# A change to a kernel

A Trainium2 kernel in Tile for eight cores. Each change is traced through the code before it is run; then its result is given, and at the end why.

## The inputs

From the reference program:

~~~python
D_MODEL = 1024
BATCH = 1
SEQ = 512
DEPTH = 1
CHUNK = 64
Q_BLOCK = 128
FOX_HEADS = 6
FOX_HEAD_DIM = 64
FOX_WIDTH = FOX_HEADS * FOX_HEAD_DIM
FOX_FORGET_BIAS_MEAN = 3.0
HGRN_HEADS = 4
HGRN_KEY_DIM = 128
HGRN_VAL_DIM = 96
HGRN_KEY_WIDTH = HGRN_HEADS * HGRN_KEY_DIM
HGRN_VAL_WIDTH = HGRN_HEADS * HGRN_VAL_DIM
CONV_CH = 256
CONV_WIDTH = 31
N_BRANCH = 3
BRANCH_WIDTH = FOX_WIDTH + HGRN_VAL_WIDTH + CONV_CH
D_FF = 2816
FFN_CONV_WIDTH = 3
EPS = 1e-6
IN_SIZES = (FOX_WIDTH, FOX_WIDTH, FOX_WIDTH, FOX_HEADS,
            HGRN_KEY_WIDTH, HGRN_KEY_WIDTH, HGRN_VAL_WIDTH, HGRN_VAL_WIDTH,
            CONV_CH, CONV_CH, N_BRANCH * D_MODEL)
IN_WIDTH = sum(IN_SIZES)
IN_SPLITS = tuple(int(v) for v in np.cumsum(IN_SIZES)[:-1])
kernel_name = "hybrid_fox_hgrn2_conformer_gated_trunk"
_first_inputs = setup_float32
_narrow_inputs = setup_float32
~~~

The reference program's inputs, by name, type and shape, before any split over the cores:

~~~text
x: bfloat16 [1, 512, 1024]
norm_mix_g: bfloat16 [1, 1024]
w_in: bfloat16 [1, 1024, 6534]
fox_forget_b: bfloat16 [1, 6]
fox_q_norm_g: bfloat16 [1, 64]
fox_k_norm_g: bfloat16 [1, 64]
hgrn_lb_logits: bfloat16 [1, 512]
hgrn_out_norm_g: bfloat16 [1, 96]
conv_dw_w: bfloat16 [1, 31, 256]
conv_dw_b: bfloat16 [1, 256]
conv_norm_g: bfloat16 [1, 256]
conv_norm_b: bfloat16 [1, 256]
gate_b: bfloat16 [1, 3072]
w_branch: bfloat16 [1, 1024, 1024]
w_out: bfloat16 [1, 1024, 1024]
norm_ffn_g: bfloat16 [1, 1024]
w_up: bfloat16 [1, 1024, 5632]
ffn_dw_w: bfloat16 [1, 3, 2816]
ffn_dw_b: bfloat16 [1, 2816]
w_down: bfloat16 [1, 2816, 1024]
~~~

## The kernel

This version passes the check below. Parts that the changes do not touch are left out, as marked.

~~~python
from contextlib import ExitStack
import numpy as np
import ml_dtypes
from concourse import mybir, bass
AF = mybir.ActivationFunctionType
ALU = mybir.AluOpType
AX = mybir.AxisListType
BF = mybir.dt.bfloat16
F32 = mybir.dt.float32
G = [list(range(8))]
EPS = 1e-6
PSUM = bass.MemoryType.PSUM
def input_shard_spec():
    return {}
def _consts():
    r = np.arange(128)
    u, t = r[:, None], r[None, :]
    ident = (u == t).astype(np.float32)
    dl, mk = [], []
    for h in (64, 32, 16, 8, 4, 2, 1):
        mid = (t // (2 * h)) * (2 * h) + h
        right = t >= mid
        dl.append(np.where(right, (u >= mid) & (u <= t), (u > t) & (u < mid)))
        mk.append((u // (2 * h) == t // (2 * h)) & (u % (2 * h) < h) & (t % (2 * h) >= h))
    dl.append(u <= t)
    mk.append(u == t)
    suf = u > t
    ones = np.ones((128, 128))
    neg = np.where(t > u, -1e30, 0.0)
    bd = np.tile(np.eye(32), (4, 1))
    a = np.concatenate([ident, suf, ones, neg, bd] + dl, 1).astype(ml_dtypes.bfloat16)
    m = np.concatenate(mk, 1).astype(ml_dtypes.bfloat16)
    f = np.concatenate([(u <= t), ones], 1).astype(np.float32)
    flags = np.zeros((8, 128), np.float32)
    flags[1::2] = 1.0
    return a, m, f, flags
def kernel(tc, ins, outs):
    nc = tc.nc
    out = outs[0]
    pid = nc.partition_id()
# ... lines 41 to 46 stand in the diff
    d_a = nc.inline_tensor(ca_, name="const_a")
    d_m = nc.inline_tensor(cm_, name="const_m")
    d_f = nc.inline_tensor(cf_, name="const_f")
    d_fl = nc.inline_tensor(cfl_, name="const_fl")
    V, S, T, P = nc.vector, nc.scalar, nc.tensor, nc.gpsimd
    def rsq(o, i, eps):
        S.activation(o, i, AF.Ln, bias=eps)
        S.activation(o, o, AF.Exp, scale=-0.5)
    def sig_log(o, x, e):
        S.activation(e, x, AF.Abs)
        S.activation(e, e, AF.Exp, scale=-1.0)
        S.activation(e, e, AF.Ln, bias=1.0)
        V.scalar_tensor_tensor(o, x, 0.0, e, ALU.min, ALU.subtract)
    def tt(o, a, b, op):
        return V.tensor_tensor(o, a, b, op)
    with tc.sbuf_pool(name="main", bufs=1) as sb:
        def tl(shape, dt, name, tag=None, bufs=1):
            return sb.tile(shape, dt, name=name, tag=tag or name, bufs=bufs)
        gsend, grecv = tl([128, 8, 192], BF, "gsend"), tl([128, 8, 192], BF, "grecv")
# ... lines 66 to 71 stand in the diff
        osend = [tl([64, 256], BF, f"osend{i}") for i in range(4)]
        orecv = [tl([64, 8, 256], BF, f"orecv{i}") for i in range(4)]
        SP = nc.sync
        E = mybir.EngineType
        stack = ExitStack()
# ... lines 77 to 83 stand in the diff
        c_id = tl([128, 128], BF, "c_id")
        c_a = tl([128, 3 * 128 + 32 + 1024], BF, "c_a")
# ... lines 86 to 92 stand in the diff
        wcol = tl([128, 8], BF, "wcol")
        cb = tl([32, 1], BF, "cb")
        gb = tl([128, 3], BF, "gb")
        lng, lnb = tl([128, 2], BF, "lng"), tl([128, 2], BF, "lnb")
        gffn = tl([128, 8], BF, "gffn")
        xm = tl([64, 1024], BF, "xm")
        wba, wbb, wbc = tl([128, 3, 1024], BF, "wba"), tl([96, 4, 1024], BF, "wbb"), tl([128, 2, 1024], BF, "wbc")
        wout = tl([128, 8, 1024], BF, "wout")
        wdn = tl([128, 3, 1024], BF, "wdn")
        MT = [(0, 128), (128, 128), (256, 96)]
        fw, fbb = tl([128, 3, 3], BF, "fw"), tl([128, 3], BF, "fbb")
        epst = tl([128, 1], F32, "epst")
        U = tl([128, 552], BF, "U")
        aug = tl([128, 4, 2, 66], BF, "aug")
        gcol = tl([66, 1], F32, "gcol")
        zero = tl([128, 512], BF, "zero")
        id2 = tl([64, 64], BF, "id2")
# ... lines 110 to 131 stand in the diff
        SP.dma_start(out=wbc[:], in_=wb[768:1024, :].rearrange("(k p) c -> p k c", p=128))
        SP.dma_start(out=wba[:], in_=wb[0:384, :].rearrange("(k p) c -> p k c", p=128))
        SP.dma_start(out=wbb[:], in_=wb[384:768, :].rearrange("(k p) c -> p k c", p=96))
        for i in range(2):
            SP.dma_start(out=wout[:, 4 * i:4 * i + 4, :],
                         in_=ins["w_out"][0].rearrange("(k p) c -> p k c", p=128)[:, 4 * i:4 * i + 4, :])
        gmf = tl([128, 8], F32, "gmf")
        V.memset(zero[:], 0.0)
        P.dma_start(out=fb[:], in_=ins["fox_forget_b"][0:1, bass.ds(ha, 1)].to_broadcast([128, 1]))
        P.memset(wcol[96:128, :], 0.0)
        for q in range(4):
            n = 8 if q < 3 else 7
            P.dma_start(out=wcol[32 * q:32 * q + 32, 0:n],
                        in_=ins["conv_dw_w"][0, 8 * q:8 * q + n, bass.ds(pid * 32, 32)].rearrange("m c -> c m"))
# ... lines 146 to 152 stand in the diff
        P.dma_start(out=gho[:], in_=ins["hgrn_out_norm_g"][0:1, :].rearrange("a p -> p a"))
        P.dma_start(out=gb[:], in_=ins["gate_b"][0, bass.ds(pid * 384, 384)].rearrange("(n p) -> p n", p=128))
        P.dma_start(out=lng[:], in_=ins["conv_norm_g"][0].rearrange("(k p) -> p k", p=128))
        P.dma_start(out=lnb[:], in_=ins["conv_norm_b"][0].rearrange("(k p) -> p k", p=128))
        P.dma_start(out=gffn[:], in_=ins["norm_ffn_g"][0].rearrange("(k p) -> p k", p=128))
        ident = c_id[:]
        dsuf = c_a[:, 0:128]
        ones = c_a[:, 128:256]
        negm = c_a[:, 256:384]
        bd = c_a[:, 384:416]
        dlev = c_a[:, 416:1440]
        V.memset(epst[:], EPS)
        V.memset(aug[:, :, 0, 64:66], 1.0)
# ... lines 166 to 173 stand in the diff
                inc = cc.remote_dma_broadcast_einops(dst, src, remote_sem=sems[i], **kw)
# ... lines 175 to 181 stand in the diff
                def sm(dt=F32):
                    return psm.tile([128, 512 if dt == F32 else 1024], dt, tag="sm", name="sm")
                def warm(n, N=512):
# ... lines 185 to 191 stand in the diff
                    if dve:
# ... lines 193 to 223 stand in the diff
                sumsq(1, True)
                sumsq(2)
                rsq(ssq[1][:], ssq[1][:], epst[:])
# ... lines 227 to 277 stand in the diff
                    eng.tensor_tensor(ks[i], Eb[i][:, 0:7, :], kb.unsqueeze(1).to_broadcast([128, 7, 128]), ALU.mult)
                def h_qs(i, eng):
                    qb = qT_h[:, i * 128:(i + 1) * 128]
                    eng.tensor_tensor(qs[i], Eb[i], qb.unsqueeze(1).to_broadcast([128, 8, 128]), ALU.mult)
                def h_score(i):
                    qb = qT_h[:, i * 128:(i + 1) * 128]
                    kb = kT_h[:, i * 128:(i + 1) * 128]
                    pa = big()
                    for l in range(8):
                        if l < 7:
                            T.matmul(pa[:, l * 128:(l + 1) * 128], ks[i][:, l, :], qs[i][:, l, :], start=True, stop=True)
                        else:
                            T.matmul(pa[:, l * 128:(l + 1) * 128], kb, qb, start=True, stop=True)
# ... lines 291 to 368 stand in the diff
                        T.transpose(ptr[0:66, a * 512 + t * 128:a * 512 + (t + 1) * 128], aug[:, t, a, :], ident)
# ... lines 370 to 375 stand in the diff
                    N = (qt + 1) * 128
                    ps = sm()
                    T.matmul(ps[:, 0:N], qT[:, qt * 128:N], kT[:, 0:N], start=True, stop=False)
                    T.matmul(ps[:, qt * 128:N], ident, negm, start=False, stop=True)
                    V.tensor_reduce(nm[qt][:], ps[:, 0:N], AX.X, ALU.max, negate=True)
                    Pr = tl([128, 512], BF, f"Pr{qt}")
                    S.activation(Pr[:, 0:N], ps[:, 0:N], AF.Exp, bias=nm[qt][:], accum_out=rsum[qt][:])
                    return Pr
                def at_t(qt, Pr):
                    N = (qt + 1) * 128
                    pp = sm(BF)
# ... lines 387 to 393 stand in the diff
                    po2 = sm()
                    for j in range(qt + 1):
                        T.matmul(po2[:, 0:64], PT[:, j * 128:(j + 1) * 128], vb[:, j, :], start=j == 0, stop=j == qt)
                    on = sb.tile([128, 64], BF, name="on", tag="on", bufs=2)
                    V.tensor_scalar(on[:], po2[:, 0:64], rsum[qt][:], None, ALU.mult)
                    return on
                def at_f(qt, on):
                    pot = sm(BF)
# ... lines 402 to 453 stand in the diff
                PT1 = at_t(1, Pr1)
# ... lines 455 to 494 stand in the diff
                tt(mu2[:], mu[:], mu[:], ALU.mult)
                var = tl([128, 64], F32, "var")
                V.scalar_tensor_tensor(var[:], pl[:, 64:128], 1.0 / 256.0, mu2[:], ALU.mult, ALU.subtract)
                V.tensor_scalar(var[:], var[:], 0.0, None, ALU.max)
                rsq(var[:], var[:], epst[:])
                yl = tl([128, 2, 64], F32, "yl")
                tt(yl[:], yc[:], mu[:].unsqueeze(1).to_broadcast([128, 2, 64]), ALU.subtract)
                tt(yl[:], yl[:], var[:].unsqueeze(1).to_broadcast([128, 2, 64]), ALU.mult)
                for i in range(2):
                    V.tensor_scalar(yl[:, i, :], yl[:, i, :], lng[:, i:i + 1], lnb[:, i:i + 1], ALU.mult, ALU.add)
                ye = tl([128, 2, 64], F32, "ye")
                yls = tl([128, 2, 64], F32, "yls")
                sig_log(yls[:], yl[:], ye[:])
                S.activation(yls[:], yls[:], AF.Exp)
# ... lines 509 to 514 stand in the diff
                gv = grecv[:].rearrange("p R (i r) -> p (R i) r", r=64)
                for n in (2, 0, 1):
                    S.activation(gt[:, 8 * n:8 * n + 8, :], gv[:, 8 * n:8 * n + 8, :], AF.Tanh, scale=0.5)
                S.preload_act_table_set("natural_log_exp_and_others")
                V.tensor_scalar(id2[:], ident[0:64, 0:64], 2.0, None, ALU.mult)
                ya = tl([128, 3, 64], BF, "ya")
                V.tensor_copy(ya[0:64, :, :], arecv[:, 0:6:2, :])
                V.tensor_copy(ya[64:128, :, :], arecv[:, 1:6:2, :])
                bsel = tl([96, 4, 64], BF, "bsel")
                tt(bsel[:], brecv[:, 0:8:2, :], brecv[:, 1:8:2, :], ALU.add)
                pC, pA, pB = ps8(), ps8(), ps8()
# ... lines 526 to 538 left out
                def gmul(o, n, pp, hs):
                    V.scalar_tensor_tensor(o[:, hs, :], gt[:, 8 * n + hs.start:8 * n + hs.stop, :], 1.0, v8(pp[:])[:, hs, :], ALU.add, ALU.mult)
                gmul(m1, 2, pC, slice(0, 8))
                gmul(m2, 0, pA, slice(0, 8))
                tt(m1[:], m1[:], m2[:], ALU.add)
                for h in range(2):
                    hs = slice(4 * h, 4 * h + 4)
                    gmul(m3, 1, pB, hs)
                    tt(mg[:, hs, :], m1[:, hs, :], m3[:, hs, :], ALU.add)
                pX = [ps8(), ps8()]
# ... lines 549 to 551 left out
                pS = ps8()
                def v4(ap):
                    return ap.rearrange("p (j r) -> p j r", j=4)
                for kh in range(2):
                    for j in range(8):
                        o_ = pX[j // 4][:, (j % 4) * 64:(j % 4 + 1) * 64]
                        if kh == 0:
                            T.matmul(o_, xm[:, j * 128:(j + 1) * 128], id2[:], start=j % 4 == 0, stop=False)
                        for k in range(4 * kh, 4 * kh + 4):
                            T.matmul(o_, wout[:, k, j * 128:(j + 1) * 128], mg[:, k, :], start=False, stop=k == 7 and j % 4 == 3)
                for h in range(2):
                    hs = slice(4 * h, 4 * h + 4)
                    S.activation(sq2[:, hs, :], v4(pX[h][:, 0:256]), AF.Square, scale=1.0 / 64.0)
                    V.scalar_tensor_tensor(x2g[:, hs, :], v4(pX[h][:, 0:256]), 0.5, gffn[:, hs].unsqueeze(2).to_broadcast([128, 4, 64]), ALU.mult, ALU.mult)
                    for j in range(4 * h, 4 * h + 4):
                        T.matmul(pS[:, 0:64], ones, sq2[:, j, :], start=j == 0, stop=j == 7)
                r2 = tl([128, 64], F32, "r2")
                rsq(r2[:], pS[:, 0:64], epst[:])
                S.preload_act_table_set("silu_and_others")
                for h in range(4):
                    tt(hsend[h][:], x2g[:, 2 * h:2 * h + 2, :], r2[:].unsqueeze(1).to_broadcast([128, 2, 64]), ALU.mult)
                    send(hrecv[h][:], hsend[h][:], 4 + h, repeat="R p j r -> S p R j r")
# ... lines 574 to 585 stand in the diff
                    return pd8.tile([128, 512], F32, tag="d", name="d")
                pgt = [ps9() for _ in range(3)]
                pvt = [ps9() for _ in range(3)]
                hid = tl([128, 3, 512], BF, "hid", "wz_h")
                def up(p_, w, m, ks_):
# ... lines 591 to 615 stand in the diff
                        for jj in range(2):
                            j = pc_ * 2 + jj
                            for m in ms:
                                n = MT[m][1]
                                T.matmul(pd[jj][:], wdn[0:n, m, j * 128:(j + 1) * 128], hid[0:n, m, :], start=m == 0, stop=m == 2)
                    for jj in range(2):
                        (V.tensor_copy if jj else S.copy)(dsend[pc_][:, :, jj, :], pd[jj][:].rearrange("p (s r) -> p s r", s=8))
                    send(drecv[pc_][:], dsend[pc_][:], 8 + pc_, rearrange="R p S j r -> S p R j r")
                w9 = ps9()
                for _ in range(3):
                    T.matmul(w9[:], zero[:, 0:128], zero[:], start=True, stop=True)
                for q in range(4):
                    pf = ps9()
                    for jq in range(2):
                        j = q * 2 + jq
                        o_ = pf[0:64, jq * 128:(jq + 1) * 128]
                        T.matmul(o_, x2b[:, j, :], ident, start=True, stop=False)
                        for r in range(8):
                            T.matmul(o_, drecv[q][:, r, jq, :], ident, start=False, stop=r == 7)
                    V.tensor_copy(osend[q][:], pf[0:64, 0:256])
                    send(orecv[q][:], osend[q][:], 12 + q, repeat="R p f -> S p R f")
                    SP.dma_start(out=out[0].rearrange("(R p) f -> p R f", p=64)[:, :, q * 256:(q + 1) * 256], in_=orecv[q][:])
        stack.close()
~~~

## The check

Each version is built for the chip and then run in the instruction-level simulator with its race detector on. The run must end, and the outputs must be finite and agree with the reference within bounds. A version can fail by a data race, a semaphore race, a deadlock, NaN or inf, wrong values, a read of memory that it has not written, or a refusal by the build. The simulator fills memory that was never written with NaN and refuses most reads of bytes that still belong to an earlier tile. Tile gives a tile its slot at its first write; tiles of one tag take their slots in the order in which the code first writes them, while other ready work may be reordered; a deadlock over slots is found when the kernel is built.

## Change 1, to the kernel above

~~~diff
--- before.py
+++ after.py
@@ -41,6 +41,7 @@
     half = pid % 2
     hb = pid // 2
     ha = pid % 6
+    prev = bass.ds(hb * 2, 1)
     x = ins["x"][0]
     w_in = ins["w_in"][0].rearrange("(k p) c -> p k c", p=128)
     ca_, cm_, cf_, cfl_ = _consts()
@@ -66,6 +67,7 @@
         csend, crecv = tl([32, 8, 64], BF, "csend"), tl([32, 8, 64], BF, "crecv")
         asend, arecv = tl([64, 8, 64], BF, "asend"), tl([64, 8, 64], BF, "arecv")
         bsend, brecv = tl([96, 8, 64], BF, "bsend"), tl([96, 8, 64], BF, "brecv")
+        ssend, srecv = tl([128, 96], BF, "ssend"), tl([128, 8, 96], BF, "srecv")
         hsend = [tl([128, 2, 64], BF, f"hsend{i}") for i in range(4)]
         hrecv = [tl([128, 8, 2, 64], BF, f"hrecv{i}") for i in range(4)]
         drecv = [tl([128, 8, 2, 64], BF, f"drecv{i}") for i in range(4)]
@@ -77,7 +79,8 @@
         stack.enter_context(tc.manual_schedule(engines={E.PE, E.Activation, E.DVE, E.SP, E.Pool}))
         xs = [tl([128, 1024], BF, f"xs{t}") for t in range(4)]
         wz_h = tl([128, 8, 224], BF, "wz_h")
-        wz_a = tl([128, 8, 257], BF, "wz_a")
+        wz_a = tl([128, 8, 192], BF, "wz_a")
+        wz_b = tl([128, 8, 65], BF, "wz_b")
         wz_q = tl([128, 8, 128], BF, "wz_q")
         wz_g = tl([128, 8, 96], BF, "wz_g")
         wz_gl = tl([128, 8, 384], BF, "wz_gl")
@@ -86,7 +89,7 @@
         c_m = tl([128, 8, 128], BF, "c_m")
         c_f = tl([128, 256], F32, "c_f")
         flag = tl([128, 1], F32, "flag")
-        gmix = tl([128, 8], BF, "gmix")
+        g8 = tl([8, 128], BF, "g8")
         gq, gk = tl([64, 1], BF, "gq"), tl([64, 1], BF, "gk")
         fb = tl([128, 1], BF, "fb")
         gho = tl([96, 1], BF, "gho")
@@ -110,22 +113,22 @@
         for t in range(4):
             S.dma_start(out=xs[t][:], in_=x[t * 128:(t + 1) * 128, :])
         SP.dma_start(out=c_id[:], in_=d_a[:, 0:128])
-        SP.dma_start(out=gmix[:], in_=ins["norm_mix_g"][0].rearrange("(k p) -> p k", p=128))
+        SP.dma_start(out=g8[:], in_=ins["norm_mix_g"][0].rearrange("(k p) -> k p", p=128))
         S.preload_act_table_set("natural_log_exp_and_others")
         def ldw(dst, off):
             SP.dma_start(out=dst, in_=w_in[:, :, bass.ds(off, dst.shape[2])])
+        for i in range(3):
+            ldw(wz_a[:, :, i * 64:i * 64 + 64], ha * 64 + 384 * i)
         ldw(wz_h[:, :, 0:128], hb * 128 + 1670)
         ldw(wz_h[:, :, 128:224], hb * 96 + 2182)
+        SP.dma_start(out=c_a[:], in_=d_a[:, 128:])
         ldw(wz_q[:], hb * 128 + 1158)
-        for i in range(3):
-            ldw(wz_a[:, :, i * 64:i * 64 + 64], ha * 64 + 384 * i)
-        SP.dma_start(out=c_a[:], in_=d_a[:, 128:])
-        ldw(wz_a[:, :, 192:193], ha + 1152)
-        ldw(wz_a[:, :, 193:225], pid * 32 + 3206)
-        ldw(wz_a[:, :, 225:257], pid * 32 + 2950)
-        ldw(wz_g[:], hb * 96 + 2566)
+        ldw(wz_b[:, :, 0:1], ha + 1152)
+        ldw(wz_b[:, :, 1:33], pid * 32 + 3206)
+        ldw(wz_b[:, :, 33:65], pid * 32 + 2950)
         SP.dma_start(out=c_m[:], in_=d_m[:, :].rearrange("p (l t) -> p l t", l=8))
         SP.dma_start(out=c_f[:], in_=d_f[:, :])
+        ldw(wz_g[:], hb * 96 + 2566)
         ldw(wz_gl[:], pid * 384 + 3462)
         SP.dma_start(out=xm[:], in_=x[bass.ds(pid * 64, 64), :])
         wb = ins["w_branch"][0]
@@ -146,7 +149,6 @@
         P.dma_start(out=cb[:], in_=ins["conv_dw_b"][0:1, bass.ds(pid * 32, 32)].rearrange("a p -> p a"))
         P.dma_start(out=gq[:], in_=ins["fox_q_norm_g"][0:1, :].rearrange("a p -> p a"))
         P.dma_start(out=gk[:], in_=ins["fox_k_norm_g"][0:1, :].rearrange("a p -> p a"))
-        P.tensor_copy(gmf[:], gmix[:])
         P.memset(U[:], 0.0)
         P.memset(bsend[:], 0.0)
         P.dma_start(out=flag[:], in_=d_fl[bass.ds(pid, 1), :].rearrange("a p -> p a"))
@@ -166,8 +168,8 @@
         V.memset(gcol[:], 1.0)
         with tc.collective(
             replica_groups=G,
-            shared_outs=[grecv[:], crecv[:], arecv[:], brecv[:]] + [z[:] for z in hrecv + drecv + orecv],
-            sems=16,
+            shared_outs=[srecv[:], grecv[:], crecv[:], arecv[:], brecv[:]] + [z[:] for z in hrecv + drecv + orecv],
+            sems=17,
         ) as cc:
             sems = list(cc.sems)
             def send(dst, src, i, **kw):
@@ -175,7 +177,6 @@
                 cc.wait_inc(sems[i], inc, acquire=[dst])
             A2A = "R p S f -> S p R f"
             hT = tl([128, 8, 512], BF, "hT")
-            hown = tl([128, 8, 256], BF, "hown")
             with tc.tile_pool(name="psA", bufs=2, space=PSUM) as pbig, tc.tile_pool(name="psB", bufs=4, space=PSUM) as psm:
                 def big(dt=F32):
                     return pbig.tile([128, 1024 if dt == F32 else 2048], dt, tag="big", name="big")
@@ -185,7 +186,12 @@
                     w_ = sm()
                     for _ in range(n):
                         T.matmul(w_[:, 0:N], zero[:, 0:128], zero[:, 0:N], start=True, stop=True)
+                def own(i, n=128):
+                    return bass.ds(half * 256 + i * 128, n)
                 warm(9)
+                pgm = sm(BF)
+                T.transpose(pgm[:, 0:8], g8[:], ident[0:8, 0:8])
+                V.tensor_copy(gmf[:], pgm[:, 0:8])
                 ssq = [tl([128, 1], F32, f"ss{t}") for t in range(4)]
                 def sumsq(t, dve=False):
                     sq = sb.tile([128, 1024], BF, name="sqj", tag="sqj", bufs=2)
@@ -193,31 +199,27 @@
                         V.tensor_tensor_reduce(sq[:], xs[t][:], xs[t][:], 1.0 / 1024.0, 0.0, ALU.mult, ALU.add, ssq[t][:])
                     else:
                         S.activation(sq[:], xs[t][:], AF.Square, scale=1.0 / 32.0, accum_out=ssq[t][:])
-                def xnorm(t):
-                    xn = sb.tile([128, 1024], BF, name="xn", tag="xn", bufs=2)
-                    V.tensor_scalar(xn[:], xs[t][:], ssq[t][:], None, ALU.mult)
+                def xnorm(t, eng):
+                    xn = sb.tile([128, 1024], BF, name="xn", tag="xn", bufs=3)
+                    eng.tensor_scalar(xn[:], xs[t][:], ssq[t][:], None, ALU.mult)
+                    return xn
+                def xtr(xn):
                     pt = sm(BF)
                     for k in range(8):
                         T.transpose(pt[:, k * 128:(k + 1) * 128], xn[:, k * 128:(k + 1) * 128], ident)
                     return pt
                 def evac_t(t, pt, n=8):
                     tt(hT[:, 0:n, t * 128:(t + 1) * 128], pt[:].rearrange("p (k s) -> p k s", k=8)[:, 0:n, :],
-                       gmix[:, 0:n].unsqueeze(2).to_broadcast([128, n, 128]), ALU.mult)
+                       gmf[:, 0:n].unsqueeze(2).to_broadcast([128, n, 128]), ALU.mult)
                     for k in range(n, 8):
                         S.activation(hT[:, k, t * 128:(t + 1) * 128], pt[:, k * 128:(k + 1) * 128], AF.Copy, scale=gmf[:, k:k + 1])
-                def hsrc(i):
-                    return hT[:, :, i * 128:(i + 1) * 128] if i < 2 else hown[:, :, (i - 2) * 128:(i - 1) * 128]
-                zh = big()
-                zh4 = zh[:].rearrange("p (i c) -> p i c", i=4)
-                def zh_mm(i):
-                    l = hsrc(i)
-                    for k in range(8):
-                        T.matmul(zh4[:, i, 0:224], l[:, k, :], wz_h[:, k, :], start=k == 0, stop=k == 7)
-                zs = tl([128, 4, 257], F32, "zs")
+                zs = tl([128, 4, 192], F32, "zs")
+                zbs = tl([128, 4, 65], F32, "zbs")
+                rqk = tl([128, 8], F32, "rqk")
                 def za_mm(t):
                     pz = sm()
                     for k in range(8):
-                        T.matmul(pz[:, 0:257], hT[:, k, t * 128:(t + 1) * 128], wz_a[:, k, :], start=k == 0, stop=k == 7)
+                        T.matmul(pz[:, 0:192], hT[:, k, t * 128:(t + 1) * 128], wz_a[:, k, :], start=k == 0, stop=k == 7)
                     return pz
                 sumsq(0)
                 rsq(ssq[0][:], ssq[0][:], epst[:])
@@ -227,51 +229,45 @@
                 sumsq(3)
                 rsq(ssq[2][:], ssq[2][:], epst[:])
                 rsq(ssq[3][:], ssq[3][:], epst[:])
-                pt0 = xnorm(0)
-                pt1 = xnorm(1)
+                pt0 = xtr(xnorm(0, V))
+                pt1 = xtr(xnorm(1, V))
                 evac_t(0, pt0)
-                pt2 = xnorm(2)
+                pt2 = xtr(xnorm(2, P))
                 evac_t(1, pt1)
-                zh_mm(0)
-                pt3 = xnorm(3)
-                evac_t(2, pt2, 6)
-                zh_mm(1)
+                pt3 = xtr(xnorm(3, P))
+                pz = [za_mm(0)]
+                evac_t(2, pt2, 5)
                 evac_t(3, pt3, 5)
-                V.tensor_copy(hown[:], hT[:, :, bass.ds(half * 256, 256)])
-                pz = [za_mm(0)]
-                zh_mm(2)
-                zh_mm(3)
-                hf = zh4[:, :, 0:128]
-                ex = tl([128, 4, 128], F32, "ex")
+                pz.append(za_mm(1))
+                zh = sm()
+                zh2 = zh[:, 0:448].rearrange("p (i c) -> p i c", i=2)
+                hf = zh2[:, :, 0:128]
+                for c0, c1_ in ((0, 128), (128, 224)):
+                    for i in range(2):
+                        for k in range(8):
+                            T.matmul(zh2[:, i, c0:c1_], hT[:, k, own(i)], wz_h[:, k, c0:c1_], start=k == 0, stop=k == 7)
+                V.tensor_copy(zs[:, 0, :], pz[0][:, 0:192])
+                V.tensor_copy(zs[:, 1, :], pz[1][:, 0:192])
+                ex = tl([128, 2, 128], F32, "ex")
                 S.activation(ex[:], hf, AF.Abs)
                 S.activation(ex[:], ex[:], AF.Exp, scale=-1.0)
                 S.activation(ex[:], ex[:], AF.Ln, bias=1.0)
-                pz.append(za_mm(1))
-                pq = sm()
-                for k in range(8):
-                    T.matmul(pq[:, 0:256], wz_q[:, k, :], hown[:, k, :], start=k == 0, stop=k == 7)
-                V.tensor_copy(zs[:, 0, :], pz[0][:, 0:257])
-                lfb = tl([128, 4, 128], BF, "lfb")
+                lfb = tl([128, 2, 128], BF, "lfb")
                 V.scalar_tensor_tensor(lfb[:], hf, 0.0, ex[:], ALU.min, ALU.subtract)
-                dk = tl([128, 4, 128], F32, "ex2")
+                dk = tl([128, 2, 128], F32, "ex2")
                 V.scalar_tensor_tensor(dk[:], hf, 0.0, ex[:], ALU.max, ALU.add)
-                S.copy(zs[:, 1, :], pz[1][:, 0:257])
-                qT_h = tl([128, 256], BF, "qT_h")
-                S.copy(qT_h[:], pq[:, 0:256])
-                kn = tl([128, 4, 128], BF, "kn")
+                kn = tl([128, 2, 128], BF, "kn")
                 S.activation(kn[:], dk[:], AF.Exp, scale=-1.0)
-                hib = tl([128, 4, 96], BF, "hib")
-                S.copy(hib[:], zh4[:, :, 128:224])
                 HG = [tl([128, 31, 128], BF, f"HG{i}") for i in range(2)]
                 Eb = [z[:, 0:8, :] for z in HG]
                 qs = [z[:, 8:16, :] for z in HG]
                 Am = [z[:, 16:24, :] for z in HG]
                 ks = [z[:, 24:31, :] for z in HG]
-                kT_h = tl([128, 256], BF, "kT_h")
+                kT_h, qT_h = tl([128, 256], BF, "kT_h"), tl([128, 256], BF, "qT_h")
                 def h_exp(i):
                     pe = big()
                     for h in range(2):
-                        T.matmul(pe[:, h * 512:(h + 1) * 512], lfb[:, 2 + i, :], dlev[:, h * 512:(h + 1) * 512], start=True, stop=True)
+                        T.matmul(pe[:, h * 512:(h + 1) * 512], lfb[:, i, :], dlev[:, h * 512:(h + 1) * 512], start=True, stop=True)
                     S.activation(Eb[i], pe[:].rearrange("p (l t) -> p l t", l=8), AF.Exp)
                 def h_ks(i, eng):
                     kb = kT_h[:, i * 128:(i + 1) * 128]
@@ -291,78 +287,108 @@
                     return pa
                 def h_mask(i, pa):
                     tt(Am[i], pa[:].rearrange("p (l t) -> p l t", l=8), c_m[:], ALU.mult)
+                pz.append(za_mm(2))
                 h_exp(0)
+                h_exp(1)
+                psf = sm()
+                for i in range(2):
+                    T.matmul(psf[:, i * 128:(i + 1) * 128], dsuf, lfb[:, i, :], start=True, stop=True)
                 pkt = sm(BF)
                 for i in range(2):
-                    T.transpose(pkt[:, i * 128:(i + 1) * 128], kn[:, 2 + i, :], ident)
+                    T.transpose(pkt[:, i * 128:(i + 1) * 128], kn[:, i, :], ident)
+                V.tensor_copy(zs[:, 2, :], pz[2][:, 0:192])
                 V.tensor_copy(kT_h[:], pkt[:, 0:256])
-                pz.append(za_mm(2))
-                h_exp(1)
+                pq = sm()
+                for k in range(8):
+                    T.matmul(pq[:, 0:256], wz_q[:, k, :], hT[:, k, own(0, 256)], start=k == 0, stop=k == 7)
+                h_ks(0, V)
+                V.tensor_copy(qT_h[:], pq[:, 0:256])
+                h_qs(0, V)
+                es = tl([128, 2, 128], BF, "es")
+                S.activation(es[:], psf[:, 0:256].rearrange("p (i k) -> p i k", i=2), AF.Exp)
+                hib = tl([128, 2, 96], BF, "hib")
+                S.copy(hib[:], zh2[:, :, 128:224])
+                kend = tl([128, 2, 128], BF, "kend")
+                P.tensor_tensor(kend[:], kn[:], es[:], ALU.mult)
                 pz.append(za_mm(3))
-                psf = sm()
-                for i in range(3):
-                    T.matmul(psf[:, i * 128:(i + 1) * 128], dsuf, lfb[:, i, :], start=True, stop=i > 0)
-                    if i == 0:
-                        T.matmul(psf[:, 0:128], ones, lfb[:, 1, :], start=False, stop=True)
-                V.tensor_copy(zs[:, 2, :], pz[2][:, 0:257])
-                h_qs(0, V)
-                h_ks(0, V)
-                S.copy(zs[:, 3, :], pz[3][:, 0:257])
-                es = tl([128, 3, 128], BF, "es")
-                S.activation(es[:], psf[:, 0:384].rearrange("p (i k) -> p i k", i=3), AF.Exp)
-                h_ks(1, P)
+                pzb = sm()
+                for t in range(4):
+                    for k in range(8):
+                        T.matmul(pzb[:, t * 65:(t + 1) * 65], hT[:, k, t * 128:(t + 1) * 128], wz_b[:, k, :], start=k == 0, stop=k == 7)
+                S.copy(zs[:, 3, :], pz[3][:, 0:192])
+                S.copy(zbs[:], pzb[:, 0:260].rearrange("p (t c) -> p t c", t=4))
+                h_ks(1, V)
                 h_qs(1, V)
-                kend = tl([128, 3, 128], BF, "kend")
-                tt(kend[:], kn[:, 0:3, :], es[:], ALU.mult)
                 pa0 = h_score(0)
+                KV = tl([128, 96], F32, "KV")
+                Sb = tl([128, 2, 96], BF, "Sb")
+                pst = sm()
+                for i in range(2):
+                    T.matmul(pst[:, i * 96:(i + 1) * 96], kend[:, i, :], hib[:, i, :], start=True, stop=True)
+                V.tensor_copy(KV[:], pst[:, 0:96])
+                V.scalar_tensor_tensor(ssend[:], KV[:], Eb[1][:, 7, 127:128], pst[:, 96:192], ALU.mult, ALU.add)
+                send(srecv[:], ssend[:], 16, repeat="R p f -> S p R f")
+                V.tensor_scalar(zbs[:, :, 0], zbs[:, :, 0], fb[:], None, ALU.add)
                 h_mask(0, pa0)
-                V.tensor_scalar(zs[:, :, 192], zs[:, :, 192], fb[:], None, ALU.add)
+                pa1 = h_score(1)
                 ls = tl([128, 4, 33], F32, "ls")
                 lse = tl([128, 4, 33], F32, "lse")
-                sig_log(ls[:], zs[:, :, 192:225], lse[:])
+                sig_log(ls[:], zbs[:, :, 0:33], lse[:])
                 sg = tl([128, 4, 32], F32, "sg")
                 S.activation(sg[:], ls[:, :, 1:33], AF.Exp)
-                sqk = tl([128, 4, 128], F32, "sqk", "xn", 2)
-                S.activation(sqk[:], zs[:, :, 0:128], AF.Square, scale=0.125)
+                sqk = tl([128, 4, 128], F32, "sqk", "xn", 3)
+                P.tensor_tensor(sqk[:], zs[:, :, 0:128], zs[:, :, 0:128], ALU.mult)
                 un = tl([128, 4, 32], BF, "un")
-                P.tensor_tensor(un[:], zs[:, :, 225:257], sg[:], ALU.mult)
-                vb = tl([128, 4, 64], BF, "vb")
-                P.tensor_copy(vb[:], zs[:, :, 128:192])
-                wdg = tl([128, 8, 32], BF, "wdg")
-                P.tensor_tensor(wdg[:], wcol[:].unsqueeze(2).to_broadcast([128, 8, 32]), bd.unsqueeze(1).to_broadcast([128, 8, 32]), ALU.mult)
+                P.tensor_tensor(un[:], zbs[:, :, 33:65], sg[:], ALU.mult)
                 lfx = tl([128, 4], F32, "lfx")
                 V.memset(lfx[:, 0:1], 0.0)
                 for t in range(3):
                     tt(lfx[:, 1 + t:2 + t], lfx[:, t:t + 1], ls[:, t, 0:1], ALU.add)
-                rqk = tl([128, 8], F32, "rqk")
                 V.tensor_reduce(rqk[:], sqk[:].rearrange("p t (a d) -> p (t a) d", a=2), AX.X, ALU.add)
+                V.tensor_scalar(rqk[:], rqk[:], 1.0 / 64.0, None, ALU.mult)
                 rsq(rqk[:], rqk[:], epst[:])
-                pa1 = h_score(1)
                 h_mask(1, pa1)
-                S0 = tl([128, 96], F32, "S0")
-                Sb = tl([128, 2, 96], BF, "Sb")
-                pst = sm()
-                for i in range(2):
-                    T.matmul(pst[:, 0:96], kend[:, i, :], hib[:, i, :], start=i == 0, stop=i == 1)
-                T.matmul(pst[:, 128:224], kend[:, 2, :], hib[:, 2, :], start=True, stop=True)
-                V.tensor_scalar(S0[:], pst[:, 0:96], flag[:], None, ALU.mult)
-                P.tensor_copy(Sb[:, 0, :], S0[:])
-                V.scalar_tensor_tensor(Sb[:, 1, :], S0[:], Eb[0][:, 7, 127:128], pst[:, 128:224], ALU.mult, ALU.add)
+                phg = sm()
+                for k in range(8):
+                    T.matmul(phg[0:96, 0:256], wz_g[:, k, :], hT[:, k, own(0, 256)], start=k == 0, stop=k == 7)
+                hge = tl([96, 256], F32, "hge")
+                hgl = tl([96, 256], F32, "hgl")
+                S.activation(hge[:], phg[0:96, 0:256], AF.Abs)
+                S.activation(hge[:], hge[:], AF.Exp, scale=-1.0)
+                S.activation(hge[:], hge[:], AF.Ln, bias=1.0)
+                wdg = tl([128, 8, 32], BF, "wdg")
+                vb = tl([128, 4, 64], BF, "vb")
                 for t in range(4):
-                    tt(aug[:, t, :, 0:64], zs[:, t, 0:128].rearrange("p (a d) -> p a d", a=2),
-                       rqk[:, 2 * t:2 * t + 2].unsqueeze(2).to_broadcast([128, 2, 64]), ALU.mult)
+                    P.tensor_tensor(aug[:, t, :, 0:64], zs[:, t, 0:128].rearrange("p (a d) -> p a d", a=2),
+                                    rqk[:, 2 * t:2 * t + 2].unsqueeze(2).to_broadcast([128, 2, 64]), ALU.mult)
+                P.tensor_tensor(wdg[:], wcol[:].unsqueeze(2).to_broadcast([128, 8, 32]), bd.unsqueeze(1).to_broadcast([128, 8, 32]), ALU.mult)
+                pu = sm(BF)
+                for t in range(4):
+                    T.transpose(pu[0:32, t * 128:(t + 1) * 128], un[:, t, :], ident)
+                V.tensor_copy(U[0:32, 32:544], pu[0:32, 0:512])
+                for q in range(1, 4):
+                    P.tensor_copy(U[32 * q:32 * q + 32, 32 - 8 * q:544 - 8 * q], U[0:32, 32:544])
+                P.tensor_copy(vb[:], zs[:, :, 128:192])
+                V.tensor_scalar(Sb[:, 0, :], srecv[:, prev, :].rearrange("p a f -> p (a f)"), flag[:], None, ALU.mult)
+                V.scalar_tensor_tensor(Sb[:, 1, :], Sb[:, 0, :], Eb[0][:, 7, 127:128], KV[:], ALU.mult, ALU.add)
+                V.scalar_tensor_tensor(hgl[:], phg[0:96, 0:256], 0.0, hge[:], ALU.min, ALU.subtract)
+                hgs = tl([96, 256], F32, "hgs")
+                V.tensor_scalar(hgs[:], phg[0:96, 0:256], gho[:], None, ALU.mult)
                 pc = sm()
                 T.matmul(pc[:, 0:4], c_f[:, 0:128], ls[:, :, 0], start=True, stop=False)
                 T.matmul(pc[:, 0:4], c_f[:, 128:256], lfx[:, 0:4], start=False, stop=True)
                 V.tensor_scalar(aug[:, :, 1, 64], pc[:, 0:4], -1.0, None, ALU.mult)
                 V.scalar_tensor_tensor(aug[:, :, 1, 65], pc[:, 0:4], -1.0, aug[:, :, 1, 64], ALU.mult, ALU.subtract)
                 V.scalar_tensor_tensor(gcol[0:64, :], gq[:], 0.125, gk[:], ALU.mult, ALU.mult)
-                pu = sm(BF)
-                for t in range(4):
-                    T.transpose(pu[0:32, t * 128:(t + 1) * 128], un[:, t, :], ident)
-                V.tensor_copy(U[0:32, 32:544], pu[0:32, 0:512])
-                for q in range(1, 4):
-                    P.tensor_copy(U[32 * q:32 * q + 32, 32 - 8 * q:544 - 8 * q], U[0:32, 32:544])
+                po = sm()
+                for i in range(2):
+                    o_ = po[0:96, i * 128:(i + 1) * 128]
+                    for l in range(8):
+                        T.matmul(o_, hib[:, i, :], Am[i][:, l, :], start=l == 0, stop=False)
+                    T.matmul(o_, Sb[:, i, :], qs[i][:, 7, :], start=False, stop=True)
+                sqo = tl([96, 256], BF, "sqo")
+                S.activation(sqo[:], po[0:96, 0:256], AF.Square, scale=float(96 ** -0.5))
+                tt(hgs[:], po[0:96, 0:256], hgs[:], ALU.mult)
                 ptr = sm(BF)
                 for t in range(4):
                     for a in range(2):
@@ -370,6 +396,12 @@
                 qT, kT = tl([66, 512], BF, "qT"), tl([66, 512], BF, "kT")
                 V.tensor_scalar(qT[:], ptr[0:66, 0:512], gcol[:], None, ALU.mult)
                 S.copy(kT[:], ptr[0:66, 512:1024])
+                pms = sm()
+                T.matmul(pms[0:96, 0:256], ones[0:96, 0:96], sqo[:], start=True, stop=True)
+                rs = tl([96, 256], F32, "rs")
+                S.activation(rs[:], pms[0:96, 0:256], AF.Ln, bias=epst[0:96, :])
+                V.scalar_tensor_tensor(rs[:], rs[:], -0.5, hgl[:], ALU.mult, ALU.add)
+                S.activation(rs[:], rs[:], AF.Exp)
                 nm = [tl([128, 1], F32, f"nm{q}") for q in range(4)]
                 rsum = [tl([128, 1], F32, f"rsum{q}") for q in range(4)]
                 def at_s(qt):
@@ -387,7 +419,7 @@
                     for j in range(qt + 1):
                         T.transpose(pp[:, j * 128:(j + 1) * 128], Pr[:, j * 128:(j + 1) * 128], ident)
                     PT = sb.tile([128, 512], BF, name="PT", tag="PT", bufs=2)
-                    V.tensor_copy(PT[:, 0:N], pp[:, 0:N])
+                    S.copy(PT[:, 0:N], pp[:, 0:N])
                     V.reciprocal(rsum[qt][:], rsum[qt][:])
                     return PT
                 def at_o(qt, PT):
@@ -402,52 +434,29 @@
                     T.transpose(pot[0:64, 0:128], on[:], ident)
                     V.tensor_copy(asend[:, 2 * qt:2 * qt + 2, :], pot[0:64, 0:128].rearrange("p (s r) -> p s r", s=2))
                 def gate(n):
-                    pg = sm()
+                    pg = big()
                     for k in range(8):
-                        T.matmul(pg[:], wz_gl[:, k, n * 128:(n + 1) * 128], hT[:, k, :], start=k == 0, stop=k == 7)
+                        T.matmul(pg[:, 0:512], wz_gl[:, k, n * 128:(n + 1) * 128], hT[:, k, :], start=k == 0, stop=k == 7)
                     return pg
                 def gate_f(n, pg):
-                    S.activation(gsend[:, :, n * 64:(n + 1) * 64], pg[:].rearrange("p (s r) -> p s r", s=8), AF.Identity, bias=gb[:, n:n + 1])
-                phg = sm()
-                for k in range(8):
-                    T.matmul(phg[0:96, 0:256], wz_g[:, k, :], hown[:, k, :], start=k == 0, stop=k == 7)
-                hge = tl([96, 256], F32, "hge")
-                hgl = tl([96, 256], F32, "hgl")
-                sig_log(hgl[:], phg[0:96, 0:256], hge[:])
-                hgs = tl([96, 256], F32, "hgs")
-                V.tensor_scalar(hgs[:], phg[0:96, 0:256], gho[:], None, ALU.mult)
-                po = sm()
-                for i in range(2):
-                    o_ = po[0:96, i * 128:(i + 1) * 128]
-                    T.matmul(o_, Sb[:, i, :], qs[i][:, 7, :], start=True, stop=False)
-                    for l in range(8):
-                        T.matmul(o_, hib[:, 2 + i, :], Am[i][:, l, :], start=False, stop=l == 7)
-                sqo = tl([96, 256], BF, "sqo")
-                S.activation(sqo[:], po[0:96, 0:256], AF.Square, scale=float(96 ** -0.5))
-                tt(hgs[:], po[0:96, 0:256], hgs[:], ALU.mult)
-                Pr3 = at_s(3)
-                pms = sm()
-                T.matmul(pms[0:96, 0:256], ones[0:96, 0:96], sqo[:], start=True, stop=True)
-                rs = tl([96, 256], F32, "rs")
-                S.activation(rs[:], pms[0:96, 0:256], AF.Ln, bias=epst[0:96, :])
-                V.scalar_tensor_tensor(rs[:], rs[:], -0.5, hgl[:], ALU.mult, ALU.add)
-                S.activation(rs[:], rs[:], AF.Exp)
-                tt(bsend[:, bass.ds(half * 4, 4), :], hgs[:].rearrange("p (s r) -> p s r", s=4),
-                   rs[:].rearrange("p (s r) -> p s r", s=4), ALU.mult)
-                send(brecv[:], bsend[:], 3, rearrange=A2A)
+                    S.activation(gsend[:, :, n * 64:(n + 1) * 64], pg[:, 0:512].rearrange("p (s r) -> p s r", s=8), AF.Identity, bias=gb[:, n:n + 1])
                 pcv = sm()
                 for m in range(8):
                     T.matmul(pcv[0:32, :], wdg[:, m, :], U[:, 2 + m:514 + m], start=m == 0, stop=m == 7)
                 S.activation(csend[:], pcv[0:32, :].rearrange("p (s r) -> p s r", s=8), AF.Identity, bias=cb[:])
+                tt(bsend[:, bass.ds(half * 4, 4), :], hgs[:].rearrange("p (s r) -> p s r", s=4),
+                   rs[:].rearrange("p (s r) -> p s r", s=4), ALU.mult)
+                send(brecv[:], bsend[:], 3, rearrange=A2A)
                 send(crecv[:], csend[:], 0, rearrange=A2A)
+                Pr3 = at_s(3)
+                Pr2 = at_s(2)
                 pg0 = gate(0)
-                Pr2 = at_s(2)
                 PT3 = at_t(3, Pr3)
-                gate_f(0, pg0)
                 Pr1 = at_s(1)
                 on3 = at_o(3, PT3)
                 PT2 = at_t(2, Pr2)
                 Pr0 = at_s(0)
+                gate_f(0, pg0)
                 pg1 = gate(1)
                 at_f(3, on3)
                 on2 = at_o(2, PT2)
@@ -455,40 +464,24 @@
                 at_f(2, on2)
                 on1 = at_o(1, PT1)
                 PT0 = at_t(0, Pr0)
-                gate_f(1, pg1)
                 at_f(1, on1)
                 on0 = at_o(0, PT0)
                 at_f(0, on0)
                 send(arecv[:], asend[:], 1, rearrange=A2A)
-                pg2 = gate(2)
-                gate_f(2, pg2)
-                send(grecv[:], gsend[:], 2, rearrange=A2A)
-            wup = ins["w_up"][0].rearrange("(k p) c -> p k c", p=128)
-            wug, wuv = tl([128, 8, 352], BF, "wug", "HG0"), tl([128, 8, 352], BF, "wuv", "HG1")
-            SP.dma_start(out=wug[:], in_=wup[:, :, bass.ds(pid * 352, 352)])
-            for m, (o, n) in enumerate(MT):
-                SP.dma_start(out=fw[0:n, m, :], in_=ins["ffn_dw_w"][0, :, bass.ds(pid * 352 + o, n)].rearrange("t c -> c t"))
-                SP.dma_start(out=fbb[0:n, m:m + 1], in_=ins["ffn_dw_b"][0:1, bass.ds(pid * 352 + o, n)].rearrange("a c -> c a"))
-            SP.dma_start(out=wuv[:], in_=wup[:, :, bass.ds(pid * 352 + 2816, 352)])
-            SP.dma_start(out=wdn[:, 0:2, :], in_=ins["w_down"][0, bass.ds(pid * 352, 256), :].rearrange("(k p) c -> p k c", p=128))
-            SP.dma_start(out=wdn[0:96, 2, :], in_=ins["w_down"][0, bass.ds(pid * 352 + 256, 96), :])
-            with tc.tile_pool(name="psC", bufs=8, space=PSUM) as pc8:
-                def ps8(dt=F32):
-                    return pc8.tile([128, 512 if dt == F32 else 1024], dt, tag="c", name="c")
-                def warm8(n, N=512):
-                    w_ = ps8()
-                    for _ in range(n):
-                        T.matmul(w_[:, 0:N], zero[:, 0:128], zero[:, 0:N], start=True, stop=True)
+                gate_f(1, pg1)
                 yc = tl([128, 2, 64], BF, "yc")
                 for q in range(4):
                     V.tensor_copy(yc[32 * q:32 * q + 32, :, :], crecv[:, q:8:4, :])
                 ycq = tl([128, 2, 64], BF, "ycq")
                 tt(ycq[:], yc[:], yc[:], ALU.mult)
-                pl = ps8()
+                pg2 = gate(2)
+                pl = sm()
                 for i in range(2):
                     T.matmul(pl[:, 0:64], ones, yc[:, i, :], start=i == 0, stop=i == 1)
                 for i in range(2):
                     T.matmul(pl[:, 64:128], ones, ycq[:, i, :], start=i == 0, stop=i == 1)
+                gate_f(2, pg2)
+                send(grecv[:], gsend[:], 2, rearrange=A2A)
                 mu = tl([128, 64], F32, "mu")
                 V.tensor_scalar(mu[:], pl[:, 0:64], 1.0 / 256.0, None, ALU.mult)
                 mu2 = tl([128, 64], F32, "mu2")
@@ -509,6 +502,23 @@
                 ycs = tl([128, 2, 64], BF, "ycs")
                 tt(ycs[:], yl[:], yls[:], ALU.mult)
                 S.preload_act_table_set("silu_and_others")
+                warm(6)
+            wup = ins["w_up"][0].rearrange("(k p) c -> p k c", p=128)
+            wug, wuv = tl([128, 8, 352], BF, "wug", "HG0"), tl([128, 8, 352], BF, "wuv", "HG1")
+            SP.dma_start(out=wug[:], in_=wup[:, :, bass.ds(pid * 352, 352)])
+            for m, (o, n) in enumerate(MT):
+                SP.dma_start(out=fw[0:n, m, :], in_=ins["ffn_dw_w"][0, :, bass.ds(pid * 352 + o, n)].rearrange("t c -> c t"))
+                SP.dma_start(out=fbb[0:n, m:m + 1], in_=ins["ffn_dw_b"][0:1, bass.ds(pid * 352 + o, n)].rearrange("a c -> c a"))
+            SP.dma_start(out=wuv[:], in_=wup[:, :, bass.ds(pid * 352 + 2816, 352)])
+            SP.dma_start(out=wdn[:, 0:2, :], in_=ins["w_down"][0, bass.ds(pid * 352, 256), :].rearrange("(k p) c -> p k c", p=128))
+            SP.dma_start(out=wdn[0:96, 2, :], in_=ins["w_down"][0, bass.ds(pid * 352 + 256, 96), :])
+            with tc.tile_pool(name="psC", bufs=8, space=PSUM) as pc8:
+                def ps8(dt=F32):
+                    return pc8.tile([128, 512 if dt == F32 else 1024], dt, tag="c", name="c")
+                def warm8(n, N=512):
+                    w_ = ps8()
+                    for _ in range(n):
+                        T.matmul(w_[:, 0:N], zero[:, 0:128], zero[:, 0:N], start=True, stop=True)
                 def v8(ap):
                     return ap.rearrange("p (j r) -> p j r", j=8)
                 gt = tl([128, 24, 64], BF, "gt", "zs")
@@ -574,12 +584,9 @@
                 for h in range(2):
                     S.activation(x2b[:, 4 * h:4 * h + 4, :], v4(pX[h][:, 0:256]), AF.Copy, scale=0.5)
                 warm8(9)
-            wdiag = tl([128, 3, 3, 128], BF, "wdiag", "ex2")
-            gsb = tl([128, 3, 514], BF, "gsb", "wz_a")
-            P.memset(gsb[:, :, 0:2], 0.0)
+            fwf = tl([128, 3, 3], F32, "fwf")
             for m, (o, n) in enumerate(MT):
-                P.tensor_tensor(wdiag[0:n, m, :, :], fw[0:n, m, :].unsqueeze(2).to_broadcast([n, 3, 128]),
-                                c_id[0:n, :].unsqueeze(1).to_broadcast([n, 3, 128]), ALU.mult)
+                P.tensor_copy(fwf[0:n, m, :], fw[0:n, m, :])
             dsend = [tl([128, 8, 2, 64], BF, f"dsend{i}", f"xs{i}") for i in range(4)]
             with tc.tile_pool(name="psD", bufs=8, space=PSUM) as pd8:
                 def ps9():
@@ -591,25 +598,22 @@
                     o, n = MT[m]
                     for k in ks_:
                         T.matmul(p_[0:n, :], w[:, k, o:o + n], hrecv[k // 2][:, :, k % 2, :], start=k == 0, stop=k == 7)
-                def conv(m):
-                    o, n = MT[m]
-                    pv = ps9()
-                    for i in range(3):
-                        T.matmul(pv[0:n, :], wdiag[0:n, m, i, 0:n], gsb[0:n, m, i:i + 512], start=i == 0, stop=i == 2)
-                    s1 = sb.tile([128, 512], BF, name="s1", tag="s1", bufs=3)
-                    S.activation(s1[0:n, :], pv[0:n, :], AF.Silu, bias=fbb[0:n, m:m + 1])
-                    return s1
                 for p_ in range(4):
                     for m in range(3):
                         up(pgt[m], wug, m, (2 * p_, 2 * p_ + 1))
+                c1s = []
                 for m, (o, n) in enumerate(MT):
-                    (S.copy if m % 2 else V.tensor_copy)(gsb[0:n, m, 2:514], pgt[m][0:n, :])
-                s1s = []
+                    up(pvt[m], wuv, m, range(0, 8))
+                    c1 = tl([128, 512], F32, f"c1{m}", "xn", 3)
+                    S.activation(c1[0:n, :], pgt[m][0:n, :], AF.Identity, scale=fwf[0:n, m, 2:3], bias=fbb[0:n, m:m + 1])
+                    c1s.append(c1)
                 for m, (o, n) in enumerate(MT):
-                    up(pvt[m], wuv, m, range(0, 4))
-                    s1s.append(conv(m))
-                    up(pvt[m], wuv, m, range(4, 8))
-                    tt(hid[0:n, m, :], pvt[m][0:n, :], s1s[m][0:n, :], ALU.mult)
+                    c1, g_ = c1s[m], pgt[m]
+                    V.scalar_tensor_tensor(c1[0:n, 1:], g_[0:n, 0:511], fw[0:n, m, 1:2], c1[0:n, 1:], ALU.mult, ALU.add)
+                    V.scalar_tensor_tensor(c1[0:n, 2:], g_[0:n, 0:510], fw[0:n, m, 0:1], c1[0:n, 2:], ALU.mult, ALU.add)
+                    s1 = sb.tile([128, 512], BF, name="s1", tag="s1", bufs=3)
+                    S.activation(s1[0:n, :], c1[0:n, :], AF.Silu)
+                    tt(hid[0:n, m, :], pvt[m][0:n, :], s1[0:n, :], ALU.mult)
                 for pc_ in range(4):
                     pd = [ps9(), ps9()]
                     for ms in ((0, 1), (2,)):
~~~

### Trace

1. The hunks in the diff's order.
 - `prev = bass.ds(hb * 2, 1)` is new. `ssend` [128,96] and `srecv` [128,8,96] are added.
 - `wz_a` (257 columns) splits into `wz_a` (192) and `wz_b` (65). `gmix` becomes `g8` [8,128]. The SP loads are reordered.
 - Pool's `gmf` copy goes. `sems=17`, and `srecv` joins `shared_outs`. `hown` goes; `own()` gives dynamic slices of `hT`. `gmf` now comes from a PE transpose.
 - Tag `xn` goes from 2 slots to 3; `xnorm` may run on Pool. `zh` moves from `big` to `sm` and holds two chunks.
 - HGRN is computed for the core's own half only; the state travels through `send(..., 16)`. Q/K squares and `aug` move to Pool.
 - `gate` moves to `big`, PT copies move to ACT, and the conv norm moves ahead of psC.
 - The FFN conv becomes ACT plus two VectorE operations on `c1{m}` (tag `xn`); `wdiag` and `gsb` go.

2. Is `gmf` written before use? `T.transpose(pgm[:, 0:8], g8[:], ident[0:8, 0:8])` turns [8,128] into [128,8], and `V.tensor_copy(gmf[:], pgm[:, 0:8])` precedes every `evac_t`. `g8` and `c_id` are loaded by SP. The bf16 transpose writes 8 elements per row, an even unit-step run, so the pairing rule in the Trainium skill's PSUM page is met. `evac_t` takes `pt` from PSUM and `gmf` from SBUF, so only one tensor input is in PSUM. Closed.

3. Column bookkeeping. Old 192, 193:225 and 225:257 become 0, 1:33 and 33:65 of `wz_b`, with the same DRAM offsets. The readers use `zbs[:, :, 0]`, `zbs[:, :, 0:33]` and `zbs[:, :, 33:65]`. `pzb` uses 4×65 = 260 fp32 columns, inside the 512 of a bank. These match.

4. `own(i)` is half*256 + i*128: 0 and 128 for half 0, 256 and 384 for half 1, so the end is at most 512. It stands as the stationary operand in `zh` and as the moving operand in `pq` and `phg`. All four `evac_t` calls come before. Could the dynamic range escape tracking? The operand is an ordinary slice of `hT`, of the kind already used on VectorE; the Trainium skill does not say how a register offset on PE is treated. No printed line refuses it, so a small risk stays open.

5. `zh` in one bank: 2×224 = 448 columns, 1792 B. The groups run in sequence: (0,128) for i=0, i=1, then (128,224) for i=0, i=1. Each runs k=0..7 with start at k=0 and stop at k=7. A later start clears bits, not data, as the Trainium skill's PSUM page states, and no earlier group resumes. Closed. The two-group uses in `pst` and `po` are sequential as well.

6. Slots of `sm`, four of them. Order: warm, pgm, pt0, pt1, pt2, pt3, pz0, pz1, zh, pz2, psf, pkt, pq, pz3, pzb, pst, phg, pu, pc, po, ptr, pms, pcv. Tight place: does `pq` block? `zh` stays live until `S.copy(hib[:], ...)`, which stands after `pq`. `pz2` and `pkt` are read by VectorE before `pq`, so a free slot can come from them. Under strict rotation `pq` would need `zh`: ACT must pass Eb0, Eb1, `es` and then `hib`. These need `pe` and `psf`, both earlier on PE, and nothing in that chain needs `pq`. No cycle either way.

7. Later slots. `phg` lives until `hgs`; meanwhile `pu` is taken, and `pc` comes after `hgs`. `po` ends at `tt(hgs...)`. `ptr` is read by `qT` and `kT`; `pms` by `rs`. In attention each `ps`, `pp`, `po2`, `pot` is read within a few lines, and ACT's order Pr3, Pr2, PT3, Pr1, PT2, Pr0 waits on earlier PE work and VectorE's `nm`. `big`: pe0, pe1, pa0, pa1, pg0, pg1, pg2; `gate_f(0)` precedes pg1 and `gate_f(1)` precedes pg2. No deadlock found.

8. The state exchange. The old form summed tokens 0..255 locally; the new form sends KV·exp(total of chunk 1) + pst1. `Eb[1][:, 7, 127:128]` is level `u <= t` at t=127, the whole chunk's decay. For core 5, hb=2 and `prev`=4, the half-0 core of that head; flag is 1 on odd cores. For core 4, flag 0 multiplies a finite value. `Sb[:, 1]` = Sb0·Eb0 + KV follows. Values agree, with bf16 rounding only.

9. Is `srecv` synchronised? `send(srecv[:], ssend[:], 16, ...)` waits with `cc.wait_inc(sems[i], inc, acquire=[dst])`, and `Sb` is computed later from `srecv`. Index 16 is unique: the others are 0 to 15, and `sems=17`. `ssend` is written once. Each core issues its send before its own read, and the data it sends needs only local work, so no cross-core cycle forms through `srecv`. Closed.

10. New Pool work includes `xn` for t=2,3, `kend`, `sqk`, `aug`. All operands are SBUF; `zs` and `zbs` are evacuated by VectorE or ACT. `sqk` loses its 0.125 scale, so `rqk` gets ×1/64 before `rsq`: same value. `aug` columns 0:64 precede `ptr`, as do columns 64 and 65.

11. Tags. `xn`: bf16 1024 = 2048 B, `sqk` 4·128·4 = 2048 B, `c1` 512·4 = 2048 B. All use 3 slots, and the three `c1` tiles fill them after `sqk` is reduced. `gt` on `zs`: 24·64·2 = 3072 B against 4·192·4 = 3072 B, a fit. HG tags are unchanged. Space: `hown` (4096 B) leaves, and growth of `xn`, `srecv`, `ssend` and `KV` is about 4160 B, offset by halved `ex`, `kn`, `lfb`. No pressure.

12. FFN conv: the old output is w0·g[t−2]+w1·g[t−1]+w2·g[t]+b. The new form starts with w2·g+b, adds w1·g into 1: and w0·g into 2:. At t=0 only w2 remains; at t=511, g[510] and g[509] are read. `fwf` is fp32, written over 0:n for each m, and all reads keep 0:n. The in-place `c1` operands coincide exactly. `pgt` and `pvt` take 6 of 8 banks, and `pd` takes the other two first. Correct.

13. `pl` in psB: `yc` needs `crecv`, sent earlier on semaphore 0, with no VectorE work after `yc` needed for that send. The `rsq` and `sig_log` uses come before `S.preload_act_table_set("silu_and_others")`. `warm(6)` stays inside the pool.

14. Weighing: no failing line was found. The riskiest new access is VectorE's read of `srecv[:, prev, :]`, closed by `cc.wait_inc(sems[i], inc, acquire=[dst])`. What remains is a builder objection to PE dynamic operands, for which nothing printed speaks. The forecast is a pass.

Verdict before the run: it passes the check (chance of passing: 80 in 100).

### Result

The version passed the check.

## Why change 1 passed

A near version deadlocked:

~~~text
concourse.bass_interp.DeadlockException: Deadlock detected!
Tile c12_1100 (needed by I-1101, InstActivation from kernel.py::607) is waiting for a slot of tag 'sqj' of pool 'main' (bufs=2); all of that tag's slots are held by c10_1080, c11_1090.
If the tiles on a line above must be live at the same time, raise bufs= for their tag or give some of them another tag.
Core 0, ins I-1105, InstActivation from kernel.py::614 deadlocked waiting for instruction I-1101, InstActivation from kernel.py::607 to start in instruction I-1105
Core 0, ins I-1106, InstTensorTensor from kernel.py::62 deadlocked waiting for instruction I-1105, InstActivation from kernel.py::614 to complete in instruction I-1106
[cut]
~~~

From that version to this one:

~~~diff
--- before.py
+++ after.py
@@ -586,5 +586,6 @@
                 warm8(9)
             fwf = tl([128, 3, 3], F32, "fwf")
-            P.tensor_copy(fwf[:], fw[:])
+            for m, (o, n) in enumerate(MT):
+                P.tensor_copy(fwf[0:n, m, :], fw[0:n, m, :])
             dsend = [tl([128, 8, 2, 64], BF, f"dsend{i}", f"xs{i}") for i in range(4)]
             with tc.tile_pool(name="psD", bufs=8, space=PSUM) as pd8:
@@ -604,5 +605,5 @@
                 for m, (o, n) in enumerate(MT):
                     up(pvt[m], wuv, m, range(0, 8))
-                    c1 = tl([128, 512], F32, f"c1{m}", "sqj", 2)
+                    c1 = tl([128, 512], F32, f"c1{m}", "xn", 3)
                     S.activation(c1[0:n, :], pgt[m][0:n, :], AF.Identity, scale=fwf[0:n, m, 2:3], bias=fbb[0:n, m:m + 1])
                     c1s.append(c1)
~~~

The easiest place to break was the FFN convolution, where three `c1{m}` tiles live at once. The first loop writes `c1` for m = 0, 1, 2 and only stores them in `c1s`; `S.activation(s1[0:n, :], c1[0:n, :], AF.Silu)` frees the first one in the second loop. All three first writes and the Silu calls stand on ScalarE, under `tc.manual_schedule`, so the third write cannot let a later Silu pass. Three slots are therefore needed, and `c1 = tl([128, 512], F32, f"c1{m}", "xn", 3)` gives three.

The near version put them on tag `sqj` with 2 slots. Its message names that: `c12_1100` waits while `c10_1080` and `c11_1090` hold every slot, and ScalarE's I-1105 waits for I-1101 to start. The rule, a slot is taken at first write and held while the tile is live, comes from the message and the statement of the check.

Tag `xn` is free by then: the `xn` tiles are read by transposes, and `sqk` by the `V.tensor_reduce` into `rqk`. All tiles there take 2048 bytes per partition.

The other differing line copies `fw` per m over `0:n`. For m = 2 the loads fill only 96 partitions, so the near version's whole-tile copy also read unwritten bytes; the deadlock came first, and that read was not run.

The trace in hindsight. Step 11 decided it: "the three `c1` tiles fill them after `sqk` is reduced" is the slot count that the near version lacked; step 12 covers the `0:n` copy.

Step 6 holds: its list agrees with the code, VectorE's copies of `pz2` and `pkt` stand before `pq`, and under strict rotation `pq` would take the slot of `zh`, the fourth before it, which ScalarE frees without needing `pq`.

Step 12's "the other two first" holds: `w9` comes after `pd`. The pass settles step 4's doubt about dynamic PE operands for the build and simulator; the chip was not run. Step 9 quotes the printed `cc.wait_inc` line, but is wrong that the send "waits with" it: the call executes nothing and holds no engine, and this core's later accesses of the `acquire=` buffers wait for the count, here VectorE's read of `srecv` for `Sb`.

To carry over. When a loop is split so that its tiles are all written before any is consumed on the same in-order engine, count the tiles live together against the slots of their tag, and check that the tag's earlier tiles have had their last read.
